# A change to a kernel

A Trainium2 kernel in raw Bass. Each change is traced through the code before it is run; then its result is given, and at the end why.

## The inputs

From the reference program:

~~~python
D_MODEL = 1024
BATCH = 1
SEQ = 128
DEPTH = 2
DEC_BATCH = 1
DEC_SEQ = 256
PAST_LEN = 128
GRID_W = 64
ROPE_BASE = 10000.0
N_HEADS = 8
N_KV_HEADS = 2
GROUPS = N_HEADS // N_KV_HEADS
HEAD_DIM = 64
WINDOW = 128
BLOCK = 128
Q_DIM = N_HEADS * HEAD_DIM
KV_DIM = N_KV_HEADS * HEAD_DIM
POOL_SIZES = (2, 4, 8, 16)
N_POOL_GROUPS = len(POOL_SIZES)
POOL_DIM = D_MODEL // 2
POOL_GROUP_DIM = POOL_DIM // N_POOL_GROUPS
IN_DIM = Q_DIM + 2 * KV_DIM + POOL_DIM
MIX_OUT = Q_DIM + POOL_DIM
CONV_DIM = D_MODEL
CONV_WIDTH = 31
N_KEYS = 128
N_EXPERTS = N_KEYS * N_KEYS
PEER_HEADS = 8
PEER_QDIM = 256
PEER_HALF = PEER_QDIM // 2
PEER_TOPK = 16
PEER_CHUNK = 128
N_ATTN_LAYERS = (DEPTH + 1) // 2
N_CONV_LAYERS = DEPTH // 2
EPS = 1e-6
NEG = -1e30
kernel_name = "hybrid_prefix_diffusion_step"
_drawn_inputs = setup_inputs
def setup_inputs(seed: int = 0) -> dict:
    key = jax.random.key(seed)
    ks = iter(jax.random.split(key, 40))
    nrm = lambda shape, s=1.0: jax.random.normal(next(ks), shape, jnp.float32) * s
    D = D_MODEL
    L, LA, LC = DEPTH, N_ATTN_LAYERS, N_CONV_LAYERS
    return {
        'x_prompt': nrm((BATCH, SEQ, D)),
        'x_sample': nrm((DEC_BATCH, DEC_SEQ, D)),
        'c': nrm((DEC_BATCH, D)),
        'cache_k': nrm((DEC_BATCH, LA, PAST_LEN, N_KV_HEADS, HEAD_DIM)),
        'cache_v': nrm((DEC_BATCH, LA, PAST_LEN, N_KV_HEADS, HEAD_DIM)),
        'c_ctx': nrm((D,)),
        'mod_w': nrm((L, D, 6 * D), 0.5 * D ** -0.5),
        'mod_b': nrm((L, 6 * D), 0.02),
        'norm_mix_g': 1.0 + nrm((L, D), 0.1),
        'norm_ffn_g': 1.0 + nrm((L, D), 0.1),
        'w_in': nrm((LA, D, IN_DIM), D ** -0.5),
        'attn_sink': nrm((LA, N_HEADS)),
        'w_pool': nrm((LA, N_POOL_GROUPS, POOL_GROUP_DIM, POOL_GROUP_DIM), POOL_GROUP_DIM ** -0.5),
        'pool_scale': 1.0 + nrm((LA, POOL_DIM), 0.1),
        'w_out': nrm((LA, MIX_OUT, D), MIX_OUT ** -0.5),
        'conv_w1': nrm((LC, D, 2 * CONV_DIM), D ** -0.5),
        'conv_b1': nrm((LC, 2 * CONV_DIM), 0.02),
        'conv_dw': nrm((LC, CONV_WIDTH, CONV_DIM), CONV_WIDTH ** -0.5),
        'conv_dw_b': nrm((LC, CONV_DIM), 0.02),
        'conv_ln_g': 1.0 + nrm((LC, CONV_DIM), 0.1),
        'conv_ln_b': nrm((LC, CONV_DIM), 0.02),
        'conv_w2': nrm((LC, CONV_DIM, D), CONV_DIM ** -0.5),
        'conv_b2': nrm((LC, D), 0.02),
        'peer_wq': nrm((L, D, PEER_HEADS * PEER_QDIM), D ** -0.5),
        'peer_keys': nrm((L, PEER_HEADS, 2, N_KEYS, PEER_HALF), PEER_HALF ** -0.5),
        'peer_u': nrm((L, N_EXPERTS, D), D ** -0.5),
        'peer_v': nrm((L, N_EXPERTS, D), 1.0),
        'final_norm_g': 1.0 + nrm((D,), 0.1),
    }
def setup_inputs(seed=0):
    import zlib
    import numpy as np
    out = dict(_drawn_inputs(seed))
    spreads = {}
    factors = {'attn_sink': 6.1,
     'conv_b1': 4.651,
     'conv_dw_b': 3.775,
     'conv_ln_b': 4.989,
     'conv_b2': 3.75}
    for name, (base, spread) in spreads.items():
        noise = np.random.default_rng([zlib.crc32(name.encode()), seed]).standard_normal(out[name].shape)
        drawn = base * np.exp(spread * noise) if base else spread * noise
        out[name] = __import__('jax').numpy.asarray(drawn.astype(out[name].dtype))
    for name, factor in factors.items():
        out[name] = (out[name] * factor).astype(out[name].dtype)
    return out
~~~

## The kernel

This version passes the check below. Parts that the changes do not touch are left out, as marked.

~~~python
from contextlib import ExitStack
import concourse.bass as bass
from concourse import mybir
import numpy as np
ALU = mybir.AluOpType
ACT = mybir.ActivationFunctionType
AX = mybir.AxisListType
F32 = mybir.dt.float32
F32R = mybir.dt.float32r
BF16 = mybir.dt.bfloat16
U32 = mybir.dt.uint32
P = 128
D = 1024
KC = D // P
CTX = 128
LAT = 256
T = CTX + LAT
# ... lines 18 to 25 left out
SCALE = HEAD_DIM ** -0.5
WINDOW = 128
PAST = 128
ROW = CTX + 2 * (PAST + LAT)
POOL_SIZES = (2, 4, 8, 16)
NG = len(POOL_SIZES)
PAD = max(POOL_SIZES) // 2
POOL_W = PAD + CTX + PAD + LAT + PAD
CONV_WIDTH = 31
# ... lines 35 to 40 stand in the diff
HS = 2 * PEER_HEADS
TOPK = 16
LOWEST = -3.0e38
NS = CTX
ND = T - NS
ND_TILES = ND // P
TOK = 4
CHUNK = 32
NCHUNK = ND // CHUNK
# ... lines 50 to 65 left out
RING = 4
# ... lines 67 to 69 left out
MSLOTS = 4
# ... lines 71 to 74 left out
SEGMENTS = [("in", 10), ("out", 8), ("wq0", HS), ("u0", N_KEYS), ("v0", N_KEYS),
            ("w1", 16), ("w2", 8), ("wq1", HS), ("u1", N_KEYS), ("v1", N_KEYS)]
M0, R0 = {}, {}
_m = _r = 0
for _name, _count in SEGMENTS:
    M0[_name], R0[_name] = _m, _r
# ... lines 81 to 85 left out
def since(engine, semaphore, count):
    if isinstance(count, int) and count <= 0:
        return
    engine.wait_ge(semaphore, count)
def rounds(engine, count, body, peel=False):
    if peel:
        body(0)
    with engine.Fori(int(peel), count) as i:
        body(i)
def constants():
# ... lines 96 to 112 left out
    for g, w in enumerate(POOL_SIZES):
        for _, start, n in SEGS:
            s = np.arange(n)
            count = np.clip(s + (w - w // 2), 0, n) - np.clip(s - w // 2, 0, n)
# ... lines 117 to 121 left out
def build(nc, io):
    ctx = ExitStack()
    with ctx:
        def sb(name, shape, dt=F32):
            return ctx.enter_context(nc.sbuf_tensor(name, shape, dt))
        def sem(name):
            return ctx.enter_context(nc.semaphore(name))
# ... lines 129 to 146 left out
        b1 = sb("b1", [P, 2 * KC])
        dw = sb("dw", [P, KC, CONV_WIDTH])
        cvecs = sb("cvecs", [P, 4, KC])
# ... lines 150 to 162 left out
        stat = uv_stat[:, 0:4 * CONV_OUT].rearrange("p (s t) -> p s t", s=4)
        work = sb("work", [P, WORK])
        ps = ctx.enter_context(nc.psum_tensor("ps", [P, 8, 512], F32))
        PROJ = 0
# ... lines 167 to 182 left out
        diag = hots[:, 0:CONV_WIDTH * P].rearrange("p (j k) -> p j k", k=P)
# ... lines 184 to 187 left out
        def region(*shape, at=None):
            if at is not None:
                place[0] = at
            n = int(np.prod(shape))
            v = work[:, place[0]:place[0] + n]
            place[0] += n
            assert place[0] <= WORK, place[0]
            names = "abcd"[:len(shape)]
            return v if len(shape) == 1 else v.rearrange(
                f"p ({' '.join(names)}) -> p {' '.join(names)}", **dict(zip(names, shape)))
        cos = region(LAT, at=0)
        sin = region(LAT)
        mask = region(2, PAST + LAT)
        inv = region(NG, T)
        w_pool = region(NG, P)
        cache_k = region(PAST)
        cache_v = region(P)
        qk_at = place[0]
        qk = region(5, T)
        turned = region(5, LAT)
        v_at = place[0]
        v_nat = region(NT, P)
        u_pad = region(NG, POOL_W)
        sums_at = place[0]
        sum_a = region(NG, POOL_W)
        sum_b = region(NG, POOL_W)
        idle = turned.rearrange("p c t -> p (c t)")
        logits = (region(ROW), region(ROW), idle[:, 0:ROW])
        p_t = ((region(512), region(ROW - 512)),
               (ga[:, :, :].rearrange("p a t -> p (a t)")[:, D:D + 512], idle[:, ROW:ROW + ROW - 512]))
        sm = region(3, 5, 3)
        pooled = region(NG, T)
        shift_w = [work[:, start + n * D:start + (n + 1) * D] for start, count in ((qk_at, 3), (sums_at, 5))
                   for n in range(count)]
        shift_rows = work[0:2, sums_at + 5 * D:sums_at + 6 * D]
        assert qk_at + 3 * D <= v_at and sums_at + 6 * D <= place[0]
# ... lines 224 to 231 stand in the diff
        key_us = region(NT, HS, TOPK)
        key_m = region(NT, HS, TOPK).bitcast(U32)
        pos = region(P // 2).bitcast(U32)
        after_topk = place[0]
        sel = region(4, NT, P, at=max(after_topk, 2 * N_KEYS * CHUNK))
        gsum = region(2, NT * PEER_HEADS)
        col_key = region(2, ND)
        col_g = region(ND)
        after_cols = place[0]
        g_in = region(2, NCHUNK, QUAD * CHUNK, at=after_cols)
        wf = region(WBUFS, ND)
        uv_work = region(2 * D)
        a_in = region(4, ND, at=2 * N_KEYS * CHUNK)
        hf_flat = hf[:, :, :].rearrange("p k t -> p (k t)")
        uv_rows = (hf_flat[:, 0:2 * D], uv_work, uv_stat[:, :], hots[:, 0:2 * D])
        y_rows = region(NT, D, at=4096)
        mod_late = region(MSLOTS, D, at=4096)
# ... lines 249 to 267 left out
        block_done = sem("block_done")
        proj_taken = sem("proj_taken")
# ... lines 270 to 311 left out
        rows_loaded = [sem(f"rows_loaded{b}") for b in range(UVBUFS)]
        dot_done = sem("dot_done")
        bent = sem("bent")
        wgt_ready = sem("wgt_ready")
        rows_used = sem("rows_used")
        chosen_ready = sem("chosen_ready")
        h_rows_ready = sem("h_rows_ready")
        identr_ready = sem("identr_ready")
        y_done = sem("y_done")
# ... lines 321 to 327 stand in the diff
        diag_used = sem("diag_used")
        conv_done = sem("conv_done")
        conv_taken = sem("conv_taken")
        mean_done = sem("mean_done")
        centred = sem("centred")
        csq_ready = sem("csq_ready")
        out_ready = sem("out_ready")
        out_stored = sem("out_stored")
        a_dram = nc.dram_tensor("a_dram", (N_KEYS, P, ND), F32).ap()
        g_dram = nc.dram_tensor("g_dram", (NCHUNK, P, N_KEYS * CHUNK), F32).ap()
        g_quads = g_dram.rearrange("c p (q i t) -> p q c (i t)", i=QUAD, t=CHUNK)
        def one(ap, n):
            return ap[bass.ds(n, 1)].rearrange("a p n -> (a p) n")
# ... lines 341 to 343 left out
        small = [
            (sink[:, :], io["sink"]), (pool_scale[:, :], io["pool_scale"]),
            (b1[:, :], io["b1"]), (dw[:, :, :], io["dw"]), (cvecs[:, :, :], io["cvecs"]),
# ... lines 347 to 352 left out
        def _(sp):
# ... lines 354 to 361 left out
            def stream(name, first, count, body):
                m0, r0 = M0[name] + first, R0[name] + first
                if count == body:
                    for j in range(body):
                        sp.wait_ge(lo_ready, r0 + j - RING + 1)
                        load(name, first + j, m0 + j)
                    return
                with sp.Fori(0, count // body) as i:
                    for j in range(body):
                        sp.wait_ge(lo_ready, i * body + (r0 + j - RING + 1))
                        load(name, i * body + (first + j), m0 + j)
            def mod_load_late(k):
                sp.dma_start(mod_late[:, k, :], one(io["mod_w"], MOD_EARLY + k)).then_inc(mod_raw[k], 16)
            for dst, src in ((x[:, :, :], io["x"]), (mod_b[:, :], io["mod_b"]), (gains[:, :, :], io["gains"]),
                             (ident[:, :], io["c_ident"]), (cvec[:, :, :], io["c_cols"])):
                sp.dma_start(dst, src).then_inc(first_loaded, 16)
# ... lines 378 to 385 left out
            for dst, src in small:
                sp.dma_start(dst, src).then_inc(small_loaded, 16)
# ... lines 388 to 404 left out
            for layer in range(DEPTH):
# ... lines 406 to 431 left out
                def beside(i, j, more):
                    sp.wait_ge(block_done, i * 8 + (v0 + j + 1))
                    if more or j < 8 - RING:
                        load(name, i * 8 + (j + RING), v0 + j)
                    elif after:
                        load(after, j - (8 - RING), v0 + j)
                    if more and j % 4 == 3:
                        s = j // 4
                        sp.dma_start(g_in[:, s].unsqueeze(1),
                                     g_quads[:, bass.ds(i * 2 + (s + 2), 1)]).then_inc(g_loaded[s], 16)
# ... lines 442 to 451 left out
                with sp.Fori(0 if layer else MOD_ROUNDS, N_KEYS // 8 - 1) as i:
                    for j in range(8):
                        beside(i, j, True)
                for j in range(8):
                    if j < 8 - RING or after:
                        beside(N_KEYS // 8 - 1, j, False)
                if layer == 0:
                    sp.wait_ge(mod_summed, 2 * SUM_BLOCKS)
                    sp.dma_start(keys[:, :, :], io["keys"][1]).then_inc(keys_loaded, 16)
                    stream("w1", RING, 16 - RING, 4)
                    stream("w2", 0, 8, 4)
# ... lines 463 to 468 left out
        def _(pool):
# ... lines 470 to 473 left out
            def low(r, m):
                pool.wait_ge(hi_ready, r + 1)
                nc.gpsimd.tensor_tensor(w_lo[:, m % RING, :], raw[:, m % RING, :],
                                        w_hi[:, m % RING, :].bitcast(F32), ALU.subtract).then_inc(lo_ready, 1)
            def lows(name, first, count):
                m0, r0 = M0[name] + first, R0[name] + first
                if count % 4 or count <= 4:
                    for j in range(count):
                        low(r0 + j, m0 + j)
                    return
                with pool.Fori(0, count // 4) as i:
                    for j in range(4):
                        low(i * 4 + (r0 + j), m0 + j)
            def gather(layer, q):
                if q >= UVBUFS:
                    pool.wait_ge(rows_used, layer * SLOTS + q - UVBUFS + 1)
                nc.gpsimd.indirect_dma_start(
                    out=uv_rows[q % UVBUFS], out_offset=None, in_=io[f"uv{layer}"],
                    in_offset=bass.IndirectOffsetOnAxis(ap=picked[:, q:q + 1], axis=0),
                ).then_inc(rows_loaded[q % UVBUFS], 16)
            lows("in", 0, 10)
            lows("out", 0, LEAD)
            pool.wait_ge(small_loaded, 16 * len(small))
            pool.wait_ge(proj_taken, R0["in"] + 9)
# ... lines 498 to 502 left out
            tt = nc.gpsimd.tensor_tensor
            src, dst = u_pad, sum_a
            for g, w in enumerate(POOL_SIZES):
                half = w // 2
                back, fore = (1, 0) if w == 2 else (half // 2, half // 2)
                settle(tt(dst[:, g:NG, half:POOL_W - half + 1], src[:, g:NG, half - back:POOL_W - half + 1 - back],
                          src[:, g:NG, half + fore:POOL_W - half + 1 + fore], ALU.add))
                for s, start, n in SEGS:
                    at = PAD * (s + 1) + start
                    last = tt(pooled[:, g, start:start + n], dst[:, g, at:at + n], inv[:, g, start:start + n], ALU.mult)
                settle(last)
                for s, start, n in SEGS:
                    at = PAD * (s + 1) + start
                    last = tt(pooled[:, g, start:start + n], pooled[:, g, start:start + n],
                              u_pad[:, g, at:at + n], ALU.subtract)
# ... lines 518 to 527 stand in the diff
                pool.wait_ge(chosen_ready, layer + 1)
                for q in range(2):
                    gather(layer, q)
                    low(R0[u] + UBLOCKS - 2 + q, M0[u] + UBLOCKS - 2 + q)
                q = 2
                for b in range(UBLOCKS, N_KEYS):
                    low(R0[u] + b, M0[u] + b)
                    if b >= UBLOCKS + GBLOCKS or b % 2 == 0:
                        gather(layer, q)
# ... lines 537 to 540 left out
        def _(act):
# ... lines 542 to 546 left out
            def high(i, step, m, wait_free=True):
                count = i * (16 * step // RING) + 16 * (m // RING + 1)
                act.wait_ge(raw_ready[m % RING], count)
                if wait_free:
                    act.wait_ge(block_done, i * step + (m - RING + 1))
                nc.scalar.activation(w_hi[:, m % RING, :], raw[:, m % RING, :], ACT.Copy).then_inc(hi_ready, 1)
            def ahead(i, step, m):
                if not any(M0[v] <= m + LEAD < M0[v] + N_KEYS for v in ("v0", "v1")):
                    high(i, step, m + LEAD, wait_free=m + LEAD >= RING)
            def projected(i, step, m):
                act.wait_ge(block_done, i * step + (m + 1))
# ... lines 558 to 574 left out
            def normalise(n):
# ... lines 576 to 585 left out
                for k in range(KC):
                    act.wait_ge(z_ready, (n + n // 3) * KC + k + 1)
                    for g, start, count in SEGS:
                        last = nc.scalar.activation(h_hi[:, k, start:start + count], hf[:, k, start:start + count],
                                                    ACT.Identity, bias=mod_col(layer, 3 * which, k, g))
# ... lines 591 to 593 left out
            def gated(name, layer, part):
                m0 = M0[name]
                act.wait_ge(mod_ready, [MOD_EARLY - 2 * KC, SUM_BLOCKS][layer] // MSLOTS)
                with act.Fori(0, 2) as i:
                    for j in range(4):
                        ahead(i, 4, m0 + j)
                        projected(i, 4, m0 + j)
                        for g, start, n in SEGS:
                            k = i * 4 + j
                            col = bass.ds(i * 4 + ((layer * 6 + part) * KC + j), 1)
                            bias = gb2[:, bass.ds(k, 1), g:g + 1].rearrange("p a b -> p (a b)") if name == "w2" else 0.0
# ... lines 605 to 608 left out
                        last.then_inc(proj_taken, 1)
            def attention():
                act.wait_ge(small_loaded, 16 * len(small))
                def exponentials(n):
# ... lines 613 to 616 left out
                    for piece, width in enumerate((CTX, T, T)):
                        part = logits[b][:, start:start + width]
                        nc.scalar.activation(part, part, ACT.Exp, bias=sm[:, b, 1, piece:piece + 1],
                                             accum_out=sm[:, b, 2, piece:piece + 1])
                        start += width
                    nc.scalar.activation(sm[:, b, 3, :], sm[:, b, 1, :], ACT.Exp,
                                         bias=sink[:, head:head + 1]).then_inc(exp_ready, 1)
                for c in range(10):
                    ahead(0, 0, M0["in"] + c)
# ... lines 626 to 631 left out
                    projected(0, 0, M0["in"] + c)
                    src = ps[:, PROJ + (R0["in"] + c) % 2, :]
                    if c < 5:
                        last = nc.scalar.activation(qk[:, c, :], src[:, 0:T], ACT.Copy)
                    elif c < 9:
                        for g, start, n in SEGS:
                            at = PAD * (g + 1) + start
                            last = nc.scalar.activation(u_pad[:, c - 5, at:at + n], src[:, start:start + n], ACT.Copy)
                    else:
                        last = nc.scalar.activation(hf[:, 0, :], src[:, 0:T], ACT.Copy)
                    last.then_inc(proj_taken, 1)
                act.wait_ge(v_done, 1)
                nc.scalar.activation(v_nat.rearrange("p n d -> p (n d)"), ps[:, PROJ, 0:T], ACT.Copy).then_inc(v_taken, 1)
# ... lines 645 to 647 left out
                def transposed(n):
# ... lines 649 to 651 left out
                    first, rest = p_t[n % 2]
                    nc.scalar.activation(first, ps[:, 6, :], ACT.Copy)
                    nc.scalar.activation(rest, ps[:, 7, 0:ROW - 512], ACT.Copy).then_inc(pt_copied, 1)
                def pair(c):
                    act.wait_ge(att_done, 2 * c + 2)
                    nc.scalar.activation(hf[:, c, :], ps[:, PROJ + c % 2, 0:T], ACT.Copy).then_inc(att_taken, 1)
                    act.wait_ge(att_taken, c + 1)
                    high_operand(c)
                def mixed(g):
                    act.wait_ge(mixed_done, g + 1)
                    nc.scalar.activation(hf[:, PAIRS + g, :], ps[:, PROJ + 1, 0:T], ACT.Identity,
# ... lines 663 to 668 left out
                        mixed(2 * (n - 1) + 1)
                    if n >= 2 and n % 2 == 0:
                        pair(n // 2 - 1)
                    transposed(n)
                    if n + 2 < N_HEADS:
                        exponentials(n + 2)
                pair(PAIRS - 1)
                gated("out", 0, 2)
            def convolution():
# ... lines 678 to 693 stand in the diff
                        if c and j < CONV_WIDTH - 1:
                            act.wait_ge(diag_used, (c - 1) * (CONV_WIDTH - 1) + j + 1)
                        elif c:
                            act.wait_ge(conv_done, c)
                        nc.scalar.activation(diag[:, j, :], ident[:, :], ACT.Copy,
                                             scale=dw[:, CONV_DVE + c, j:j + 1]).then_inc(diag_ready, 1)
                for c in range(KC - CONV_DVE):
                    k = CONV_DVE + c
                    act.wait_ge(conv_done, c + 1)
                    nc.scalar.activation(conv[:, k, :], ps[:, ACC + 2 + c, 0:CONV_OUT], ACT.Identity,
                                         bias=cvecs[:, 0, k:k + 1]).then_inc(conv_taken, 1)
                for k in range(KC):
                    act.wait_ge(centred, k + 1)
                    nc.scalar.activation(conv_sq[:, k, :], conv[:, k, :], ACT.Square).then_inc(csq_ready, 1)
                root(CONV_OUT)
                for k in range(KC):
                    act.wait_ge(z_ready, 2 * KC + KC + k + 1)
                    for g, start, n in SEGS:
                        at = start + g * CPAD
                        last = nc.scalar.activation(hf[:, k, start:start + n], conv[:, k, at:at + n], ACT.Silu,
                                                    scale=cvecs[:, 1, k:k + 1], bias=cvecs[:, 2, k:k + 1])
                    settle(last)
                    high_operand(k)
                gated("w2", 1, 2)
            def scores(layer):
                m0, r0 = M0[f"wq{layer}"], R0[f"wq{layer}"]
# ... lines 720 to 723 left out
                def queries(i):
                    def query(j):
                        ahead(i, 4, m0 + j)
                        projected(i, 4, m0 + j)
                        if j == 0:
                            since(act, s_done, i * 4 + layer * HS)
                        nc.scalar.activation(ga[:, j, :], ps[:, PROJ + (r0 + j) % 2, 0:T],
                                             ACT.Copy).then_inc(proj_taken, 1)
                    def take(j):
                        act.wait_ge(s_done, i * 4 + (layer * HS + j + 1))
                        nc.scalar.activation(
                            s_all[:, :, bass.ds(i * 4 + j, 1), :].rearrange("p n a k -> p n (a k)"),
# ... lines 736 to 744 left out
                rounds(act, HS // 4, queries, peel=layer == 0)
            def gelu(layer, i, step, m, r, count):
                j = count % 4
                projected(i, step, m)
                since(act, a_stored[j], i * (4 * step) + 16 * (layer * N_KEYS // 4 + count // 4))
                nc.scalar.activation(ga[:, j, 0:ND], ps[:, PROJ + r % 2, 0:ND], ACT.Gelu).then_inc(proj_taken, 1)
                act.wait_ge(proj_taken, i * step + (r + 1))
                act.dma_start(one(a_dram, i * step + count), ga[:, j, 0:ND]).then_inc(a_stored[j], 16)
            def experts(layer):
                m0, r0 = M0[f"u{layer}"], R0[f"u{layer}"]
                def plain(i, first=0, count=4):
                    for j in range(first, first + count):
                        ahead(i, 4, m0 + j)
                        gelu(layer, i, 4, m0 + j, r0 + j, j)
                def weight(i, per, q):
                    at = bass.ds(i * per + q, 1)
                    act.wait_ge(dot_done, i * per + (layer * SLOTS + q + 1))
                    nc.scalar.activation(wgt[:, at], dots[:, at], ACT.Gelu).then_inc(bent, 1)
                    act.wait_ge(bent, i * per + (layer * SLOTS + q + 1))
                    nc.scalar.activation(wgt[:, at], wgt[:, at], ACT.Copy, scale=gate_s[:, at]).then_inc(wgt_ready, 1)
# ... lines 765 to 798 left out
                def beside(i, last):
                    for j in range(8):
                        if j < 4 or not last:
                            act.wait_ge(w_ready, i * 8 + (layer * N_KEYS + j + 1))
                            act.dma_start(a_in[:, j % 4, :], one(a_dram, i * 8 + (j + 4))).then_inc(a_loaded[j % 4], 16)
                        if j % 2 == 0:
                            weight(i, 4, TABLE_STEPS + TAIL + j // 2)
# ... lines 806 to 808 left out
                for half in range(2):
                    if half == 0:
                        act.wait_ge(y_done, layer + 1)
                    else:
                        act.wait_ge(block_done, v0 + N_KEYS)
# ... lines 814 to 816 left out
                for k in range(KC):
                    act.wait_ge(x_ready, layer * KC + k + 1)
# ... lines 819 to 830 left out
        def _(dve):
# ... lines 832 to 836 left out
            tt = nc.vector.tensor_tensor
            ts = nc.vector.tensor_scalar
            stt = nc.vector.scalar_tensor_tensor
# ... lines 840 to 846 left out
            def mod_group(i, step, block, k, g, ring=mod_w):
# ... lines 848 to 852 left out
                nc.vector.tensor_tensor_reduce(unread[:, g, :], ring[:, k, :], c_all[:, g, :], 1.0, 0.0,
                                               ALU.mult, ALU.add, accum_out=sums[:, k, g:g + 1]).then_inc(mod_summed, 1)
            def mod_bias(i, step, block):
                dve.wait_ge(mod_summed, i * (2 * step) + (2 * (block + MSLOTS)))
                at = bass.ds(i * step + (block + KC), MSLOTS)
                tt(mod[:, at, :], sums[:, :, :], broad(mod_b[:, at], [P, MSLOTS, 2], 2), ALU.add).then_inc(mod_ready, 1)
# ... lines 859 to 863 left out
            def mod_scales(norms):
                for n in norms:
                    layer, which = NORMS[n]
                    at = (layer * 6 + 3 * which + 1) * KC
# ... lines 868 to 884 left out
            def scale_of(bank, width):
                ts(stat[:, 0, 0:width], ps[:, bank, 0:width], 1.0 / D, EPS, ALU.mult, ALU.add).then_inc(var_ready, 1)
                inverse_root(roots[0], width)
                roots[0] += 1
            def normalise(n):
# ... lines 890 to 892 left out
                if n == 2 * DEPTH:
                    for k in range(KC):
                        stt(hf[:, k, :], x[:, k, :], gains[:, n, k:k + 1], r, ALU.mult, ALU.mult).then_inc(out_ready, 1)
# ... lines 896 to 911 left out
                def low(k):
                    parts[0] += 1
                    dve.wait_ge(hi_part, parts[0])
                    for g, start, count in SEGS:
                        cols = slice(start, start + count)
                        last = stt(h_lo[:, k, cols], hf[:, k, cols], mod_col(layer, 3 * which, k, g),
                                   h_hi[:, k, cols].bitcast(F32), ALU.add, ALU.subtract)
                    last.then_inc(operand_ready, 1)
                pipelined(scaled, low)
            def low_operand(k):
                parts[0] += 1
                dve.wait_ge(hi_part, parts[0])
                tt(h_lo[:, k, :], hf[:, k, :], h_hi[:, k, :].bitcast(F32), ALU.subtract).then_inc(operand_ready, 1)
            def square(k):
                tt(hf[:, k, :], x[:, k, :], x[:, k, :], ALU.mult).then_inc(sq_ready, 1)
            def residual(name, k):
                dve.wait_ge(proj_taken, R0[name] + k + 1)
                settle(tt(x[:, k, :], x[:, k, :], hf[:, k, :], ALU.add))
                square(k)
            def attention():
                with dve.Fori(MOD_FIRST // MSLOTS, LATE_MODS // MSLOTS) as i:
# ... lines 933 to 937 left out
                tt(turned, rot, broad(sin, [P, 5, LAT], 1), ALU.mult)
                settle(tt(qk[:, :, CTX:T], qk[:, :, CTX:T], broad(cos, [P, 5, LAT], 1), ALU.mult))
                tt(qk[:, :, CTX:T], qk[:, :, CTX:T], turned, ALU.add).then_inc(roped, 1)
# ... lines 941 to 946 left out
                def front(n):
# ... lines 948 to 953 left out
                    ts(logits[b][:, 0:CTX], ps[:, bank, 0:CTX], SCALE, None, ALU.mult)
                    stt(logits[b][:, CTX:CTX + T], ps[:, bank, CTX:CTX + T], SCALE, mask[:, 0, :], ALU.mult, ALU.add)
                    stt(logits[b][:, CTX + T:CTX + 2 * T], ps[:, bank + 1, 0:T], SCALE, mask[:, 1, :],
                        ALU.mult, ALU.add).then_inc(logits_read, 1)
# ... lines 958 to 961 left out
                    settle(ts(sm[:, b, 1, :], sm[:, b, 0, :], sink[:, head:head + 1], None, ALU.max))
                    ts(sm[:, b, 1, :], sm[:, b, 1, :], -1.0, None, ALU.mult).then_inc(max_ready, 1)
                def back(n):
                    b = n % 3
                    dve.wait_ge(exp_ready, n + 1)
                    settle(tt(sm[:, b, 4, :], sm[:, b, 2, :], sm[:, b, 3, :], ALU.add))
                    settle(nc.vector.reciprocal(sm[:, b, 4, :], sm[:, b, 4, :]))
                    start = 0
                    for piece, width in enumerate((CTX, T, T)):
                        part = logits[b][:, start:start + width]
                        last = ts(part, part, sm[:, b, 4, piece:piece + 1], None, ALU.mult)
# ... lines 973 to 984 left out
                            low_operand(PAIRS + g)
                    if n >= 3 and n % 2:
                        low_operand((n - 3) // 2)
                low_operand(PAIRS - 1)
                for k in range(KC):
                    late_mod(MSLOTS + k)
                    if k == KC - 1:
                        dve.wait_ge(mod_ready, MOD_EARLY // MSLOTS)
# ... lines 993 to 1037 stand in the diff
                    tt(conv[:, k, :], conv[:, k, :], stat[:, 0, :], ALU.subtract).then_inc(centred, 1)
                dve.wait_ge(mean_done, 2)
                scale_of(ACC + 1, CONV_OUT)
                def scaled(k):
                    tt(conv[:, k, :], conv[:, k, :], stat[:, 2, :], ALU.mult).then_inc(z_ready, 1)
                pipelined(scaled, low_operand)
                for k in range(KC):
                    residual("w2", k)
            def top_keys(layer):
# ... lines 1047 to 1049 left out
                def candidates(t, part):
# ... lines 1051 to 1056 left out
                    low = [slice(s.start, s.start + 8) for s in slots]
                    high = [slice(s.start + 8, s.stop) for s in slots]
                    at = [slice(h * TOPK, h * TOPK + 8) for h in range(half)]
# ... lines 1060 to 1062 left out
                    tt(cand[:, :, 0:wide * TOPK].rearrange("p h (a b) -> p h a b", a=wide),
                       broad(pairs[:, :, 0, 0:wide], shape, 3), broad(pairs_in[:, :, 1, :], shape, 2), ALU.add)
                    shape = [P, half, tall, wide]
                    settle(tt(cand[:, :, wide * TOPK:STAIRS].rearrange("p h (a b) -> p h a b", a=tall),
                              broad(pairs[:, :, 0, wide:TOPK], shape, 3), broad(pairs_in[:, :, 1, 0:wide], shape, 2),
                              ALU.add))
                    for h in range(half):
                        last = nc.vector.max(top[:, low[h]], cand[:, h, :])
                    settle(last)
                    for h in range(half):
                        last = nc.vector.max_index(pos[:, at[h]], top[:, low[h]], cand[:, h, :])
                    settle(last)
                    for h in range(half):
                        last = nc.vector.match_replace(cand[:, h, :], top[:, low[h]], cand[:, h, :], LOWEST)
# ... lines 1077 to 1084 left out
                    settle(ts(fours, pos, wide - 1, None, ALU.bitwise_and))
                    settle(stt(offset, fours, 1.0 / wide - 1.0, pos, ALU.mult, ALU.add))
                    settle(ts(offset, offset, float(wide), -float(TOPK * (TOPK - wide)), ALU.mult, ALU.add))
                    settle(tt(fours, offset, pos, ALU.max))
                    rank = sides.bitcast(U32).rearrange("p (s k) -> p s k", s=2)
                    ts(rank[:, 0, :], fours, TOPK * (TOPK - 1), 4, ALU.bitwise_and, ALU.logical_shift_left)
                    settle(ts(rank[:, 1, :], fours, TOPK - 1, 8, ALU.bitwise_and, ALU.logical_shift_left))
                    shape = [P, half, TOPK, TOPK]
                    for side in range(2):
                        settle(tt(marks, broad(rank[:, side, :].rearrange("p (h k) -> p h k", h=half), shape, 3),
# ... lines 1095 to 1137 left out
            def add_row(layer, i, per, q):
                dve.wait_ge(wgt_ready, i * per + (layer * SLOTS + q + 1))
                since(dve, rows_used, i * per + (layer * SLOTS + q))
                stt(y_sparse, uv_rows[q % UVBUFS][:, D:2 * D], wgt[:, bass.ds(i * per + q, 1)], y_sparse,
                    ALU.mult, ALU.add).then_inc(rows_used, 1)
            def step(layer, i, per, q):
# ... lines 1144 to 1146 left out
                stt(u_rows, u_rows, 1.0, h_rows, ALU.mult, ALU.mult,
                    accum_out=dots[:, bass.ds(i * per + q, 1)]).then_inc(dot_done, 1)
# ... lines 1149 to 1172 left out
            def sweep(layer):
                base = layer * N_KEYS
                v0 = M0[f"v{layer}"]
                def eight(i, mods):
                    for j in range(8):
# ... lines 1178 to 1180 left out
                        dve.wait_ge(block_done, i * 8 + (v0 + j - WBUFS + 1))
                        tt(wf[:, j % WBUFS, :].rearrange("p (c t) -> p c t", t=CHUNK),
                           a_in[:, j % 4, :].rearrange("p (c t) -> p c t", t=CHUNK),
                           g_in[:, j // 4, :, (j % 4) * CHUNK:(j % 4 + 1) * CHUNK], ALU.mult).then_inc(w_ready, 1)
# ... lines 1185 to 1201 left out
                if layer == 0:
                    dve.wait_ge(mod_ready, SUM_BLOCKS // MSLOTS)
                    at = (6 + 2) * KC
# ... lines 1205 to 1210 left out
                for k in range(KC):
# ... lines 1212 to 1216 left out
                    last.then_inc(x_ready, 1)
                dve.wait_ge(x_ready, (layer + 1) * KC)
# ... lines 1219 to 1229 left out
        def _(pe):
# ... lines 1231 to 1233 left out
            def project(i, step, m, r, chunks=(), first=0):
                pe.wait_ge(lo_ready, i * step + (r + 1))
                if r >= 2:
                    pe.wait_ge(proj_taken, i * step + (r - 1))
# ... lines 1238 to 1246 left out
                last.then_inc(block_done, 1)
            def project_pair(m, r):
                pe.wait_ge(lo_ready, r + 2)
                if r >= 2:
                    pe.wait_ge(proj_taken, r)
                for k in range(KC):
# ... lines 1253 to 1255 left out
                    for b in range(2):
# ... lines 1257 to 1260 left out
                        if k == KC - 1:
                            last.then_inc(block_done, 1)
# ... lines 1263 to 1279 left out
            def attention():
# ... lines 1281 to 1294 left out
                for c in range(2, 9):
                    project(0, 0, M0["in"] + c, R0["in"] + c)
                    if c == 5:
                        pe.wait_ge(small_loaded, 16 * len(small))
                        pe.wait_ge(proj_taken, R0["in"] + 5)
# ... lines 1300 to 1306 left out
                project(0, 0, M0["in"] + 9, R0["in"] + 9)
                def v_transposed():
                    pe.wait_ge(proj_taken, R0["in"] + 10)
                    for t in range(NT):
                        last = nc.tensor.transpose(ps[:, PROJ, t * P:(t + 1) * P], hf[:, 0, t * P:(t + 1) * P], ident[:, :])
# ... lines 1312 to 1321 left out
                def values_of(n):
# ... lines 1323 to 1331 left out
                    for piece, vs in enumerate(((v_nat[:, 0, rows],), lat, lat)):
                        for a, v in enumerate(vs):
                            last = mm(ps[rows, PROJ + c % 2, piece * P:(piece + 1) * P], v,
# ... lines 1335 to 1337 left out
                def mix(g):
# ... lines 1339 to 1341 left out
                    mm(ps[:, PROJ + 1, 0:T], w_pool[:, g, :], pooled[:, g, :], start=True, stop=True).then_inc(mixed_done, 1)
# ... lines 1343 to 1351 left out
                    if n in (1, 2):
                        mix(2 * (n - 1) + 1)
                    if n == 0:
                        v_transposed()
                    transposes_of(n)
                values_of(N_HEADS - 1)
                pe.wait_ge(att_taken, PAIRS - 1)
                blocks("out", [*range(PAIRS, KC), *range(PAIRS)])
            def convolution():
# ... lines 1361 to 1367 stand in the diff
                                  start=j == 0, stop=j == CONV_WIDTH - 1)
                        if j < CONV_WIDTH - 1:
                            last.then_inc(diag_used, 1)
                    last.then_inc(conv_done, 1)
# ... lines 1372 to 1379 stand in the diff
                    pe.wait_ge(csq_ready, k + 1)
                    last = mm(ps[:, ACC + 1, 0:CONV_OUT], ones[:, :], conv_sq[:, k, :], start=k == 0, stop=k == KC - 1)
                last.then_inc(mean_done, 1)
                blocks("w2")
            def scores(layer):
                m0, r0 = M0[f"wq{layer}"], R0[f"wq{layer}"]
                pe.wait_ge(keys_loaded, 16 * (layer + 1))
                def queries(i):
                    def score(j):
                        pe.wait_ge(proj_taken, i * 4 + (r0 + j + 1))
                        if j == 0:
                            since(pe, s_taken, i * 4 + layer * HS)
                        for t in range(NT):
                            last = mm(ps[:, ACC + j, t * P:(t + 1) * P], ga[:, j, t * P:(t + 1) * P],
                                      keys[:, bass.ds(i * 4 + j, 1), :].rearrange("p a k -> p (a k)"),
# ... lines 1395 to 1408 left out
                rounds(pe, HS // 4, queries, peel=True)
            def experts(layer):
                m0, r0 = M0[f"u{layer}"], R0[f"u{layer}"]
# ... lines 1412 to 1417 left out
                with pe.Fori(0, UBLOCKS // 4) as i:
                    for j in range(4):
                        project(i, 4, m0 + j, r0 + j, first=NS)
                pe.wait_ge(sel_ready, layer + 1)
                for a, s in enumerate((1, 2, 3)):
                    for t in range(ND_TILES):
                        at = a % 2 * ND + t * P
                        last = nc.tensor.transpose(ps[:, ACC + a // 2, at:at + P], sel[:, s, NT - ND_TILES + t, :],
                                                   ident[:, :])
                last.then_inc(cols_done, 1)
                def with_table(i):
                    for j in range(2 * SETS):
                        project(i, 2 * SETS, m0 + UBLOCKS + j, r0 + UBLOCKS + j, first=NS)
# ... lines 1431 to 1433 left out
                        since(pe, g_taken, i * (2 * SETS) + base)
# ... lines 1435 to 1438 left out
                rounds(pe, GBLOCKS // (2 * SETS), with_table, peel=layer == 0)
                for j in range(UBLOCKS + GBLOCKS, N_KEYS):
                    project(0, 0, m0 + j, r0 + j, first=NS)
                pe.wait_ge(g_taken, (layer + 1) * GBLOCKS)
                pe.wait_ge(proj_taken, r0 + N_KEYS)
                v0 = M0[f"v{layer}"]
                def block_of(i, j, first=False, final=False):
# ... lines 1446 to 1454 left out
                    last.then_inc(block_done, 1)
# ... lines 1456 to 1490 left out
def laid_out(i):
    def chunks(w):
# ... lines 1493 to 1502 left out
    w1 = i["conv_w1"][0].reshape(D, 2, KC, P)[:, ::-1].transpose(0, 2, 1, 3).reshape(D, 2 * D)
# ... lines 1504 to 1548 left out
~~~

## The check

Each version is built for the chip and then run in the instruction-level simulator with its race detector on. The run must end, and the outputs must be finite and agree with the reference within bounds. A version can fail by a data race, a semaphore race, a deadlock, NaN or inf, wrong values, a read of memory that it has not written, or a refusal by the build. The simulator fills memory that was never written with NaN and refuses most reads of bytes that still belong to an earlier tile.

## Change 1, to the kernel above

~~~diff
--- before.py
+++ after.py
@@ -35,6 +35,7 @@
 CPAD = CONV_WIDTH // 2
 CONV_IN = CPAD + CTX + CPAD + LAT + CPAD
 CONV_OUT = CONV_IN - 2 * CPAD
+CONV_POOL = 1
 CONV_DVE = 6
 N_KEYS = 128
 PEER_HEADS = 8
@@ -224,8 +225,9 @@
         a_pad = region(KC, CONV_IN, at=0)
         conv = region(KC, CONV_OUT)
         conv_sq = region(KC, CONV_OUT)
-        glu = region(2, 2, T)
+        glu = region(2, T)
         odd = region(2, CONV_OUT)
+        tap_sum = (ps[:, 6, 0:CONV_OUT], ps[:, 7, 0:CONV_OUT])
         stage = region(2, N_KEYS, CHUNK, at=0)
         s_all = region(NT, HS, N_KEYS, at=0)
         vals = region(NT, HS, TOPK)
@@ -321,7 +323,7 @@
         y_taken = [sem(f"y_taken{h}") for h in range(2)]
         y_turned = sem("y_turned")
         x_ready = sem("x_ready")
-        glu_out = sem("glu_out")
+        pool_tap = sem("pool_tap")
         tap_done = sem("tap_done")
         conv_ready = sem("conv_ready")
         diag_ready = sem("diag_ready")
@@ -518,10 +520,36 @@
                 last.then_inc(pooled_ready, 1)
                 src, dst = dst, (sum_b if dst is sum_a else sum_a)
             lows("out", LEAD, 8 - LEAD)
+            def convolution():
+                def tap(j):
+                    out = odd[:, 1, :] if j % 2 else conv[:, 0, :]
+                    src, w = a_pad[:, 0, j:j + CONV_OUT], dw[:, 0, j:j + 1]
+                    since(pool, pool_tap, j - 1)
+                    if j == 0:
+                        last = nc.gpsimd.tensor_scalar(out, src, w, cvecs[:, 0, 0:1], ALU.mult, ALU.add)
+                    elif j == 1:
+                        last = nc.gpsimd.tensor_scalar(out, src, w, None, ALU.mult)
+                    else:
+                        last = nc.gpsimd.scalar_tensor_tensor(out, src, w, out, ALU.mult, ALU.add)
+                    last.then_inc(pool_tap, 1)
+                for b in range(16):
+                    low(R0["w1"] + b, M0["w1"] + b)
+                    if b == 5:
+                        pool.wait_ge(proj_taken, R0["w1"] + 2)
+                    if b >= 5:
+                        tap(b - 5)
+                low(R0["w2"], M0["w2"])
+                tap(11)
+                low(R0["w2"] + 1, M0["w2"] + 1)
+                for j in range(12, CONV_WIDTH):
+                    tap(j)
+                pool.wait_ge(pool_tap, CONV_WIDTH)
+                nc.gpsimd.tensor_tensor(conv[:, 0, :], conv[:, 0, :], odd[:, 1, :], ALU.add).then_inc(pool_tap, 1)
+                for b in range(2, 8):
+                    low(R0["w2"] + b, M0["w2"] + b)
             for layer in range(DEPTH):
                 if layer:
-                    lows("w1", 0, 16)
-                    lows("w2", 0, 8)
+                    convolution()
                 u = f"u{layer}"
                 lows(f"wq{layer}", 0, HS)
                 lows(u, 0, UBLOCKS - 2)
@@ -678,16 +706,12 @@
                 def gates(i):
                     for j in range(4):
                         ahead(i, 4, M0["w1"] + j)
-                        projected(i, 4, M0["w1"] + j)
-                        src = ps[:, PROJ + (R0["w1"] + j) % 2, 0:T]
-                        s = j // 2
                         if j % 2 == 0:
-                            since(act, glu_out, i * 2)
-                            nc.scalar.activation(glu[:, s, 0, :], src, ACT.Sigmoid,
+                            projected(i, 4, M0["w1"] + j)
+                            s = j // 2
+                            act.wait_ge(proj_taken, i * 4 + (R0["w1"] + j))
+                            nc.scalar.activation(glu[:, s, :], ps[:, PROJ + (R0["w1"] + j) % 2, 0:T], ACT.Sigmoid,
                                                  bias=b1[:, bass.ds(i * 2 + (KC + s), 1)]).then_inc(proj_taken, 1)
-                        else:
-                            nc.scalar.activation(glu[:, s, 1, :], src, ACT.Identity,
-                                                 bias=b1[:, bass.ds(i * 2 + s, 1)]).then_inc(proj_taken, 1)
                 rounds(act, 4, gates, peel=True)
                 for c in range(KC - CONV_DVE):
                     for j in range(CONV_WIDTH):
@@ -993,45 +1017,40 @@
                         mod_scales([1])
                     residual("out", k)
             def convolution():
-                def product(i, s):
-                    dve.wait_ge(proj_taken, i * 4 + (R0["w1"] + 2 * s + 2))
+                def product(k):
+                    dve.wait_ge(proj_taken, R0["w1"] + 2 * k + 1)
+                    dve.wait_ge(block_done, M0["w1"] + 2 * k + 2)
                     for g, start, n in SEGS:
                         at = CPAD * (g + 1) + start
-                        last = tt(a_pad[:, bass.ds(i * 2 + s, 1), at:at + n],
-                                  glu[:, s, 0:1, start:start + n], glu[:, s, 1:2, start:start + n], ALU.mult)
-                    last.then_inc(glu_out, 1)
-                def taps(k, first, end):
-                    if first == 0:
-                        dve.wait_ge(glu_out, k + 1)
-                    for j in range(first, end):
-                        src = a_pad[:, bass.ds(k, 1), j:j + CONV_OUT]
-                        out = odd[:, 0:1, :] if j % 2 else conv[:, bass.ds(k, 1), :]
-                        w = dw[:, bass.ds(k, 1), j:j + 1].rearrange("p a b -> p (a b)")
-                        if j == 1:
-                            since(dve, conv_ready, k)
-                        since(dve, tap_done, k * CONV_WIDTH + (j - 1))
+                        last = stt(a_pad[:, k, at:at + n], ps[:, PROJ + (R0["w1"] + 1) % 2, start:start + n],
+                                   b1[:, k:k + 1], glu[:, k % 2, start:start + n], ALU.add, ALU.mult)
+                    last.then_inc(proj_taken, 1)
+                chunks = range(CONV_POOL, CONV_DVE)
+                pending = [(n, k, j) for n, k in enumerate(chunks) for j in range(CONV_WIDTH)]
+                def taps(count):
+                    for n, k, j in pending[:count]:
+                        src, w = a_pad[:, k, j:j + CONV_OUT], dw[:, k, j:j + 1]
+                        total = tap_sum[j % 2]
+                        if j < 2:
+                            since(dve, conv_ready, n)
+                        since(dve, tap_done, n * CONV_WIDTH + j - 1)
                         if j == 0:
-                            last = ts(out, src, w, cvecs[:, 0, bass.ds(k, 1)], ALU.mult, ALU.add)
+                            last = ts(total, src, w, cvecs[:, 0, k:k + 1], ALU.mult, ALU.add)
                         elif j == 1:
-                            last = ts(out, src, w, None, ALU.mult)
+                            last = ts(total, src, w, None, ALU.mult)
                         else:
-                            last = stt(out, src, w, out, ALU.mult, ALU.add)
+                            last = stt(odd[:, 0, :] if j == CONV_WIDTH - 2 else total, src, w, total, ALU.mult, ALU.add)
                         last.then_inc(tap_done, 1)
-                def joined(k):
-                    dve.wait_ge(tap_done, (k + 1) * CONV_WIDTH)
-                    tt(conv[:, bass.ds(k, 1), :], conv[:, bass.ds(k, 1), :], odd[:, 0:1, :], ALU.add).then_inc(conv_ready, 1)
-                def beside(i):
-                    product(i, 0)
-                    taps(i, 0, CONV_WIDTH // 2)
-                    product(i, 1)
-                    taps(i, CONV_WIDTH // 2, CONV_WIDTH)
-                    joined(i)
-                def alone(i):
-                    taps(i, 0, CONV_WIDTH)
-                    joined(i)
-                rounds(dve, KC // 2, beside, peel=True)
-                with dve.Fori(KC // 2, CONV_DVE) as i:
-                    alone(i)
+                        if j == CONV_WIDTH - 1:
+                            dve.wait_ge(tap_done, (n + 1) * CONV_WIDTH)
+                            tt(conv[:, k, :], tap_sum[0], odd[:, 0, :], ALU.add).then_inc(conv_ready, 1)
+                    del pending[:count]
+                dve.wait_ge(x_ready, KC)
+                for k in range(KC):
+                    product(k)
+                    if k >= CONV_POOL:
+                        taps(12)
+                taps(len(pending))
                 dve.wait_ge(mean_done, 1)
                 settle(ts(stat[:, 0, :], ps[:, ACC, 0:CONV_OUT], 1.0 / D, None, ALU.mult))
                 for k in range(KC):
@@ -1361,7 +1380,7 @@
                 blocks("w1")
                 for c in range(KC - CONV_DVE):
                     k = CONV_DVE + c
-                    pe.wait_ge(glu_out, k + 1)
+                    pe.wait_ge(proj_taken, R0["w1"] + 2 * k + 2)
                     for j in range(CONV_WIDTH):
                         pe.wait_ge(diag_ready, c * CONV_WIDTH + j + 1)
                         last = mm(ps[:, ACC + 2 + c, 0:CONV_OUT], diag[:, j, :], a_pad[:, k, j:j + CONV_OUT],
@@ -1372,8 +1391,10 @@
                 for n, k in enumerate([*range(CONV_DVE, KC), *range(CONV_DVE)]):
                     if k >= CONV_DVE:
                         pe.wait_ge(conv_taken, k - CONV_DVE + 1)
+                    elif k < CONV_POOL:
+                        pe.wait_ge(pool_tap, CONV_WIDTH + 1)
                     else:
-                        pe.wait_ge(conv_ready, k + 1)
+                        pe.wait_ge(conv_ready, k - CONV_POOL + 1)
                     last = mm(ps[:, ACC, 0:CONV_OUT], ones[:, :], conv[:, k, :], start=n == 0, stop=n == KC - 1)
                 last.then_inc(mean_done, 1)
                 for k in range(KC):
~~~

### Trace

1. The diff, in order.
- `CONV_POOL = 1` is new.
- `glu` shrinks from `region(2, 2, T)` to `region(2, T)`. `odd` follows it, and `tap_sum` names PSUM banks 6 and 7, 399 columns each.
- Semaphore `glu_out` goes and `pool_tap` arrives.
- Pool gets `convolution()`: 31 taps of chunk 0 into `conv[:, 0]` and `odd[:, 1]`, between the `low` calls of w1 and w2.
- ACT `gates` keeps only the sigmoid blocks. DVE `product(k)` reads the value block from PSUM, adds `b1`, multiplies by `glu`, and increments `proj_taken`.
- DVE `taps` is unrolled over chunks 1 to 5, accumulates in `tap_sum`, and joins into `conv`.
- PE waits on `proj_taken`, `pool_tap` and a shifted `conv_ready`.

2. Space. 8·429 + 2·8·399 = 9816 floats come before `glu`; `glu` takes 768 and `odd` 798, for an end at 11382. The region shrinks by 768 floats, so no space problem arises.

3. Can `proj_taken`, now incremented by two engines, be met by different increments? Sigmoid for block 2k waits for `R0+2k`, product k waits for `R0+2k+1`, and sigmoid k+1 waits for `R0+2k+2`. Trip k=0 gives R0+1 (ACT), then R0+2 (DVE). Trip k=3 gives R0+7, then R0+8. Trip k=7 gives R0+15, then R0+16 = R0["w2"]. The increments form a chain. ACT reaches `gated("w2")` only through `centred`, which DVE raises after all products. No semaphore race appears.

4. Projection banks. The value block is r = R0+2k+1, whose bank parity is `(R0["w1"] + 1) % 2`. PE writes that bank again for r+2 after `proj_taken >= r+1`, which is the product's own increment. DVE also waits `block_done >= M0+2k+2`, the block itself. Both sides are closed.

5. Values of the product. `stt(ps, b1[:, k], glu, add, mult)` gives (value + bias)·sigmoid. The w1 layout puts gate blocks first, and the gate bias stays at `KC + s`. One input is PSUM and the other SBUF, which is legal. `glu[:, k % 2]` matches `s = j // 2`. Sigmoid k+2 overwrites the slot after `R0+2k+4`, past product k.

6. Pool taps. Tap j waits `pool_tap >= j-1`, so taps 0 to j-2 are done. Tap 2 waits 1 and reads tap 0's output; tap 30 waits 29 and reads tap 28's. The final add waits 31 and raises 32, and PE waits `CONV_WIDTH + 1` = 32. All operands are SBUF fp32, which suits an engine without PSUM access. The Trainium skill does not say whether a scalar_tensor_tensor on Pool is refused. That remains a residual doubt.

7. Do the Pool taps start too early? At b=5 Pool waits `proj_taken >= R0+2`, the increment of product 0's last instruction. That closes the read of `a_pad[:, 0]`. Product 0 needs only blocks 0 and 1, whose lows Pool has already issued, so no cycle forms there. `low(R0["w2"] + 1, ...)` before tap 12 needs `high` for w2 block 1, issued by ACT during w1 only if LEAD is at least 2. LEAD is on a left-out line. The remaining lows come after the last tap, so a later ACT `high` in `gated` does not hold Pool's sum.

8. Banks 6 and 7. PE's convolution uses `ACC`, `ACC+1`, `ACC+2` and `ACC+3`; the value of ACC is left out. Attention shows banks 6 and 7 outside these uses, with ACT copying them long before. `dve.wait_ge(x_ready, KC)` orders DVE's own residual update from layer 0. Nothing printed shows a clash.

9. DVE tap recurrence. Chunk n, tap j waits `tap_done >= 31n + j - 1`. For n=0: tap 2 waits 1. Tap 29 waits 28, reads `tap_sum[1]` and writes `odd[:, 0]`. Tap 30 waits 29. The join waits 31. For n=1, taps 0 and 1 wait `conv_ready >= 1`, so the join has read the sums. The last join (n=4) waits 155. PE maps k=1..5 to `conv_ready` 1..5. Each instruction has one PSUM input at most. This part holds.

10. The removed blocks' waits. Old `taps` opened with `if first == 0: dve.wait_ge(glu_out, k + 1)`, placed between the product's write of `a_pad` and the same engine's taps. `glu_out` is gone. Does another line now cover that read after write?

11. First trips on DVE. k=0: `product(0)`, and no taps. k=1: `product(1)` waits `proj_taken >= R0+3` and `block_done`, writes `a_pad[:, 1, 15:143]` and `a_pad[:, 1, 158:414]`, and raises `proj_taken` to R0+4 on completion. Then `taps(12)` takes (n=0, k=1, j=0). `since(dve, conv_ready, 0)` returns at once, and `since(dve, tap_done, -1)` returns at once. The instruction `ts(total, a_pad[:, 1, 0:399], ...)` is issued directly behind the write of those columns. Tap 1 likewise has `since(..., 0)`, no wait.

12. Does queue order on DVE close it? The Trainium skill's Vector page says the pipeline drain does not make a same-engine read after write safe, and measured the tail of a just-written tile read stale without a semaphore. Printed code agrees: `residual` wraps its add in `settle` before `square`, and the old taps waited `glu_out`. Product 1's second instruction writes columns 158 to 413, and tap 0 reads to 398. The waits inside `product(1)` come before the write and say nothing about its completion. Nothing closes this pair.

13. Other chunks. Chunk 2's tap 0 comes after 31 taps of chunk 1, inside `taps(12)` at k=3, with `since(conv_ready, 1)` and `tap_done >= 30`. Those instructions are behind product 2 on a strict FIFO queue, so product 2 is covered. Chunks 3 to 5 start later still. The PE reads of `a_pad[:, 6]` and `a_pad[:, 7]` wait `proj_taken` R0+14 and R0+16, the products' own increments. The gap is chunk 1 alone.

14. Weighing. The unordered write and read of `a_pad[:, 1]` exist on every schedule, early in layer 1, and a race detector should name them even if simulated values come out right. Pool operand legality would precede it at build, and LEAD could bring a deadlock, but neither has printed support. The forecast is a data race on DVE between `product(1)` and taps 0 and 1 of chunk 1.

Verdict before the run: it fails with a data race (chance of passing: 14 in 100).

### Result

The version was refused by the build.

~~~text
ValueError: I-1748: Engine Pool is invalid for TensorScalarPtr instruction. Must be DVE. A scalar_tensor_tensor runs only on the Vector engine (DVE), and the compiler refuses the program. Use nc.vector.scalar_tensor_tensor
  line 470, in build: @block.gpsimd
  line 552, in _: convolution()
  line 540, in convolution: tap(b - 5)
  line 533, in tap: last = nc.gpsimd.scalar_tensor_tensor(out, src, w, out, ALU.mult, ALU.add)
~~~

## Trying a fix

The build message names the `else` branch of Pool's `tap`. In `convolution`, `tap(b - 5)` reaches j = 2 at b = 7, where the change issues `nc.gpsimd.scalar_tensor_tensor`, an instruction only DVE may run. Taps 0 and 1, built earlier with `nc.gpsimd.tensor_scalar`, were accepted. Taps 2 to 30 need a Pool multiply, a completion wait and a Pool add, with 399 floats for the intermediate. Moving them to DVE would undo the Pool chunk. The final `tensor_tensor` needs no change. Behind the refusal, steps 11 and 12 hold: tap 0 of chunk 1 follows `product(1)` with no completion wait. A wait on `proj_taken` inside `product` closes this for every chunk.

~~~diff
--- before.py
+++ after.py
@@ -228,4 +228,5 @@
         glu = region(2, T)
         odd = region(2, CONV_OUT)
+        pool_part = region(CONV_OUT)
         tap_sum = (ps[:, 6, 0:CONV_OUT], ps[:, 7, 0:CONV_OUT])
         stage = region(2, N_KEYS, CHUNK, at=0)
@@ -325,4 +326,5 @@
         x_ready = sem("x_ready")
         pool_tap = sem("pool_tap")
+        pool_mul = sem("pool_mul")
         tap_done = sem("tap_done")
         conv_ready = sem("conv_ready")
@@ -525,5 +527,5 @@
                     out = odd[:, 1, :] if j % 2 else conv[:, 0, :]
                     src, w = a_pad[:, 0, j:j + CONV_OUT], dw[:, 0, j:j + 1]
-                    since(pool, pool_tap, j - 1)
+                    since(pool, pool_tap, j)
                     if j == 0:
                         last = nc.gpsimd.tensor_scalar(out, src, w, cvecs[:, 0, 0:1], ALU.mult, ALU.add)
@@ -531,5 +533,7 @@
                         last = nc.gpsimd.tensor_scalar(out, src, w, None, ALU.mult)
                     else:
-                        last = nc.gpsimd.scalar_tensor_tensor(out, src, w, out, ALU.mult, ALU.add)
+                        nc.gpsimd.tensor_scalar(pool_part, src, w, None, ALU.mult).then_inc(pool_mul, 1)
+                        pool.wait_ge(pool_mul, j - 1)
+                        last = nc.gpsimd.tensor_tensor(out, out, pool_part, ALU.add)
                     last.then_inc(pool_tap, 1)
                 for b in range(16):
@@ -1026,4 +1030,5 @@
                                    b1[:, k:k + 1], glu[:, k % 2, start:start + n], ALU.add, ALU.mult)
                     last.then_inc(proj_taken, 1)
+                    dve.wait_ge(proj_taken, R0["w1"] + 2 * k + 2)
                 chunks = range(CONV_POOL, CONV_DVE)
                 pending = [(n, k, j) for n, k in enumerate(chunks) for j in range(CONV_WIDTH)]
~~~

Pool now issues only forms that the build accepted. Multiply j raises `pool_mul` to j - 1 before its add; the add raises `pool_tap` to j + 1, so 31 and 32 still hold. Tap j waits for j, freeing `pool_part`. Space ends at 11781, under the old 12150. The DVE wait counts the product's own increment, and the next sigmoid is ordered after it. Remaining risks are `LEAD`, the clearing of the `a_pad` margins and PSUM bank users on left-out lines. Chance of passing: 77 in 100.

The patched version passed the check.

The run confirms that the build takes the Pool multiply and add and that the results agree; the patched version was not run on a chip. The patch cures the fault for the check and keeps chunk 0 on Pool. It gives up the overlap of the even and odd tap chains, since both share `pool_part`. The new DVE wait follows all eight products, more than the trace's gap at chunk 1 needs, and no run tested it alone.

## Why change 1 failed

The deciding rule comes from the message: a `scalar_tensor_tensor` runs only on the Vector engine, whatever memory its operands lie in. The rule is about the operation: `nc.gpsimd.tensor_scalar` with the same per-partition scalar from `dw` was accepted.

Before the change these taps were issued by DVE through `ts` and `stt`, where both forms are allowed, and Pool's part of this convolution was the `tensor_tensor` calls of `lows`.

On a chip. The build refuses this version, so no program exists and nothing reaches a chip.

The trace in hindsight. Step 6 went wrong. It checked memory ("All operands are SBUF fp32, which suits an engine without PSUM access") and then left the operation itself as "a residual doubt". Step 14 ranked that doubt below the data race because it had no printed support, although a build refusal would come first. The printed code gave a warning, not proof: before the change, every printed compute call on `nc.gpsimd` is a `tensor_tensor`, while each printed `scalar_tensor_tensor` goes through `stt = nc.vector.scalar_tensor_tensor`.

The second fault, steps 10 to 13, is likely real but was never run by itself: the build stopped first, and the patched version adds `dve.wait_ge(proj_taken, R0["w1"] + 2 * k + 2)` at the end of `product`. The deadlock over `LEAD` that step 7 left open did not appear in the patched version, which keeps the order of the `low` calls and the taps.

To carry over. When a change moves a computation to another engine, check that the engine accepts each instruction type before tracing its semaphores. An SBUF-only operand list does not make a `scalar_tensor_tensor` legal on Pool.
